# A change to a kernel

A Trainium2 kernel in Tile. Each change is traced through the code before it is run; then its result is given, and at the end why.

## The inputs

From the reference program:

~~~python
D_MODEL = 1024
BATCH = 1
SEQ = 256
DEPTH = 2
HEAD_DIM = 64
N_HEADS = D_MODEL // HEAD_DIM
MOBA_HEADS = N_HEADS // 2
DIL_HEADS = N_HEADS - MOBA_HEADS
MOBA_BLOCK = 256
MOBA_TOPK = 3
MOBA_QCHUNK = 16
DIL_PAIRS = ((128, 1), (512, 4), (2048, 16))
DIL_BLOCK = 128
NSA_HEADS = N_HEADS
NSA_GROUPS = 4
NSA_HPG = NSA_HEADS // NSA_GROUPS
NSA_CMP_LEN = 32
NSA_CMP_STRIDE = 16
NSA_CMP_HIDDEN = 2 * HEAD_DIM
NSA_SEL_BLOCK = 64
NSA_SEL_TOPN = 16
NSA_WINDOW = 512
NSA_WIN_BLOCK = 128
NSA_QCHUNK = 32
NSA_FORCE = 1.0e6
REL_BUCKETS = 32
REL_MAX_DIST = 2048
FFN_HIDDEN = -((-8 * D_MODEL) // (3 * 256)) * 256
PLE_DIM = 256
N_EVEN = (DEPTH + 1) // 2
N_ODD = DEPTH // 2
RMS_EPS = 1e-6
ATTN_SCALE = HEAD_DIM ** -0.5
F32 = jnp.float32
kernel_name = 'hybrid_moba_dilated_nsa_block'
~~~

The reference program's inputs, by name, type and shape:

~~~text
x: float32 [1, 256, 1024]
p: float32 [2, 1, 256, 256]
rel_bias: float32 [32, 16]
norm_mix: float32 [2, 1024]
norm_ffn: float32 [2, 1024]
norm_ple: float32 [2, 1024]
w_ffn_gate: float32 [2, 1024, 2816]
w_ffn_up: float32 [2, 1024, 2816]
w_ffn_down: float32 [2, 2816, 1024]
w_ple_proj: float32 [2, 256, 1024]
w_ple_gate: float32 [2, 1024, 1024]
w_in_ab: float32 [1, 1024, 3072]
w_out_ab: float32 [1, 1024, 1024]
qn_moba: float32 [1, 64]
kn_moba: float32 [1, 64]
qn_dil: float32 [1, 64]
kn_dil: float32 [1, 64]
w_in_nsa: float32 [1, 1024, 2608]
w_out_nsa: float32 [1, 1024, 1024]
qn_nsa: float32 [1, 64]
kn_cmp: float32 [1, 64]
kn_slc: float32 [1, 64]
kn_win: float32 [1, 64]
cmp_k_pos: float32 [1, 32, 64]
cmp_k_w1: float32 [1, 2048, 128]
cmp_k_b1: float32 [1, 128]
cmp_k_w2: float32 [1, 128, 64]
cmp_k_b2: float32 [1, 64]
cmp_v_pos: float32 [1, 32, 64]
cmp_v_w1: float32 [1, 2048, 128]
cmp_v_b1: float32 [1, 128]
cmp_v_w2: float32 [1, 128, 64]
cmp_v_b2: float32 [1, 64]
~~~

## The kernel

This version passes the check below. Parts that the changes do not touch are left out, as marked.

~~~python
import math
from collections import deque
from contextlib import ExitStack
import numpy as np
import concourse.bass as bass
import concourse.tile as tile
from concourse import mybir
from concourse._compat import with_exitstack
F32 = mybir.dt.float32
F32R = mybir.dt.float32r
I32 = mybir.dt.int32
AF = mybir.ActivationFunctionType
OP = mybir.AluOpType
AX = mybir.AxisListType
S, D, F, HD, NH = 256, 1024, 2816, 64, 16
NEG = -1.0e30
EPS = 1e-6
C_GAIN = 0
C_QK = 48
C_G = 56
C_POS = 0
C_B1 = 32
C_B2K = 160
C_B2V = 224
C_TC = 288
C_ALL = 768
OUT = (1024, 256)
KN = {'stF': 7.12, 'stP': 6.0, 'st0': 1.48, 'st1': 11.0, 'sq': 3, 'LSb': 2, 'warm': 4, 'spF': 6.77, 'spP': 5.23, 'burst': 6, 'prep0': 2.6, 'prep1': 2.0, 'qk': 11.39, 'qk2': 12.0, 'qk3': 9.53, 'qk4': 13.44, 'ev': 0.63, 'gap0': 1.54, 'gap1': 2.4, 'LB0': 7.35, 'LB1': 7.66, 'LC': 2.13, 'hT': 5.0, 'cmp': 12.0, 'c0': 3.11, 'c1': 4.07, 'c2': 9.0, 'ns': 'PPVV', 'lop': 2, 'ptd': 1, 'pb': 1}
@with_exitstack
def trunk(ctx: ExitStack, tc: tile.TileContext, a, out):
    nc = tc.nc
    PS = bass.MemoryType.PSUM
    fix = ctx.enter_context(tc.tile_pool(name="fix", bufs=1))
    wp = ctx.enter_context(tc.tile_pool(name="wp", bufs=1))
    wk = ctx.enter_context(tc.tile_pool(name="wk", bufs=1))
    ps = ctx.enter_context(tc.tile_pool(name="ps", bufs=1, space=PS))
    ctx.enter_context(tc.manual_schedule(engines={mybir.EngineType.PE, mybir.EngineType.SP}))
    NRAW, NHI, NLO = 6, 4, 4
    LD, LS = 5, 2
    hg = fix.tile([128, C_G + 8 * S], F32, name="h")
    gains, h = hg[:, 0:C_G], hg[:, C_G:].rearrange("p (k s) -> p k s", s=S)
    X, XH, XL = [None, None], [None, None], [None, None]
    def new_x(i):
        X[i] = fix.tile([128, 8, 2, S], F32R, tag=f"x{i}", name=f"x{i}")
        XH[i], XL[i] = X[i][:, :, 0, :], X[i][:, :, 1, :]
    def big(i, dt):
        return fix.tile([128, (16, 16, 12)[i] * S], dt, tag=f"big{i}", name=f"big{i}")
    pp = fix.tile([128, 8, S], F32, name="pp")
    rhb = fix.tile([128, S], F32, name="rhb")
    rfb = fix.tile([128, S], F32, name="rfb")
    ones = fix.tile([128, 2], F32, name="ones")
    cst = fix.tile([128, C_ALL], F32, name="cst")
    ident = fix.tile([128, 128], F32, name="ident")
    px = fix.tile([128, 2, 2, S], F32R, name="px")
    pth, ptl = px[:, :, 0, :], px[:, :, 1, :]
    def acc_tile(n):
        return ps.tile([128, 512], F32, tag="acc", name=n, bufs=4)
    def st_tile(n):
        return ps.tile([128, 512], F32, tag="st", name=n, bufs=4)
    def wk_tile(n, shape=(128, 512)):
        return wk.tile(list(shape), F32, tag="wk", name=n, bufs=7)
    def small(n, shape, dt=F32):
        return wk.tile(list(shape), dt, tag="sm_" + n, name=n, bufs=4)
    units = []
    l1_units = []
    def plan(name, w, k0, nk, c0, N):
        pieces = [(c0, N)] if isinstance(c0, int) else c0
        rows = w[k0 * 128:(k0 + nk) * 128].rearrange("(k p) n -> p k n", p=128)
        units.append((name, [(rows[:, :, c:c + n], n) for c, n in pieces], nk, sum(n for _, n in pieces)))
    raws, his, los = {}, {}, {}
    ws = {"next": 0, "ld": 0, "sp": 0}
    def emit_load():
        i = ws["ld"]
        if i >= len(units):
            return
        _, aps, nk, N = units[i]
        r = wp.tile([128, 1024], F32, tag="raw", name="raw", bufs=NRAW)
        raws[i] = r
        c = 0
        for ap, n in aps:
            nc.sync.dma_start(out=r[:, :nk * N].rearrange("p (k n) -> p k n", k=nk)[:, :, c:c + n], in_=ap)
            c += n
        ws["ld"] += 1
    def emit_split():
# ... lines 85 to 89 left out
        hi = wp.tile([128, 1024], F32R, tag="hi", name="hi", bufs=NHI)
        lo = wp.tile([128, 1024], F32R, tag="lo", name="lo", bufs=NLO)
        n = nk * N
        m = N if i < 3 else n
        if KN["lop"] and i in l1_units and i % KN["lop"] == 0:
            m = n // 2
        for x in range(0, n, m):
            nc.scalar.activation(hi[:, x:x + m], r[:, x:x + m], AF.Copy)
            e = nc.gpsimd if KN["lop"] and x and i in l1_units and i % KN["lop"] == 0 else nc.vector
            e.tensor_tensor(lo[:, x:x + m], r[:, x:x + m], hi[:, x:x + m].bitcast(F32), op=OP.subtract)
        his[i], los[i] = hi, lo
        ws["sp"] += 1
    side = []
    clk = [0.0]
    ev = {}
    def mm(o, l, r, start, stop):
        n, m = int(np.prod(r.shape[1:])), l.shape[-1]
        f = 1.0 if l.dtype == F32R else 4.0
        clk[0] += f * max(n, m) / 2400 * (0.56 if m == 64 or l.shape[0] == 64 else 1.0)
        nc.tensor.matmul(o, l, r, start=start, stop=stop)
    def tr(o, i, idn=None):
        clk[0] += 0.109
        nc.tensor.transpose(o, i, ident if idn is None else idn)
    def side_step():
        for e in side:
            if e[1] <= clk[0]:
                try:
                    e[1] = clk[0] + next(e[0])
                except StopIteration:
                    side.remove(e)
                return True
        return False
    def tick():
        for _ in range(KN["burst"]):
            if not side_step():
                return
    def until(cond):
        n = 0
        while not cond():
            n += 1
            assert n < 20000, "stuck"
            if not side_step():
                t = min([e[1] for e in side] + [clk[0] + 0.2])
                stalls.append((clk[0], t - clk[0]))
                clk[0] = max(clk[0] + 0.01, t)
    stalls = []
    def drain(*gs):
        until(lambda: not any(e[0] in gs for e in side) if gs else not side)
    def push(g, delay=0.0):
        side.append([g, clk[0] + delay])
        return g
    def seq(*gs):
        for g in gs:
            yield from g
    def happened(name):
        return name in ev and ev[name] <= clk[0]
    def take(name, n):
        i = ws["next"]
        ks = []
        while ws["ld"] < min(i + n + LD, len(units)):
            emit_load()
        while ws["sp"] < min(i + n + (LS if n == 1 else KN["LSb"]), len(units)):
            emit_split()
        for u in range(i, i + n):
# ... lines 154 to 160 left out
    def mm_unit(name, accs, xh, xl, kx, first, last):
        early = ws["next"] < 5
        ks, N = take(name, 1)
        for k, (hi, lo) in enumerate(ks):
            if early:
                for n, (x, w) in enumerate(((xh, hi), (xl, hi), (xh, lo))):
                    for t in range(2):
                        mm(accs[t][:, :N], x[:, kx + k, t * 128:(t + 1) * 128], w, first and k == 0 and n == 0, False)
                tick()
                continue
            for t in range(2):
                sh = xh[:, kx + k, t * 128:(t + 1) * 128]
                sl = xl[:, kx + k, t * 128:(t + 1) * 128]
                o = accs[t][:, :N]
                mm(o, sh, hi, first and k == 0, False)
                mm(o, sh, lo, False, False)
                mm(o, sl, hi, False, last and k == len(ks) - 1)
            tick()
    def wide(tiles):
        return [(t, None) for t in tiles]
    def packed(tiles):
        return [(t, c) for t in tiles for c in (0, S)]
    def block_step(ks, k, b, blk, x, kx, start, stop, part=None):
        hi, lo = (w[:, b * 128:(b + 1) * 128] for w in ks[k])
        both = x(kx + k) if callable(x) else x[:, kx + k]
        t, c = blk
        o = t[:, S:2 * S] if c is None else t[:, c:c + S]
        if part != "lo":
            if c is None:
                mm(t[:, 0:2 * S], hi, both.rearrange("p e s -> p (e s)"), start, False)
            else:
                mm(o, hi, both[:, 0, :], start and c == 0, False)
                mm(o, hi, both[:, 1, :], False, False)
        if part != "hi":
            mm(o, lo, both[:, 0, :], False, stop)
    def mm_units_t(name, n, blks, x, kx, first, last):
        ks, N = take(name, n)
# ... lines 198 to 201 left out
        for i in range(0, len(order), run):
            for part in ("hi", "lo") if any(blks[b][1] is None for _, b in order[i:i + run]) else (None,):
                for k, b in order[i:i + run]:
                    p = part if blks[b][1] is None else None
                    if p or part != "hi":
# ... lines 207 to 209 left out
                        if n % 4 == 0:
                            tick()
    def plan4(name, w, k0, c0, N=512):
        plan(name, w, k0, 2, c0, N)
        plan(name, w, k0 + 2, 2, c0, N)
    def plan_pair(name, w, c0, c1, N=512):
        plan4(name, w, 0, c0, N)
        plan4(name, w, 0, c1, N)
        plan4(name, w, 4, c0, N)
        plan4(name, w, 4, c1, N)
    def plan_out(w):
        for k in range(0, 8, 2):
            for c in range(2):
                plan("out", w, k, 2, c * 512, 512)
# ... lines 224 to 257 left out
    KSKW, VSG, VW = [(1536, 256), (2048, 256)], [(1792, 256), (2560, 48)], 2304
    for k in (0, 4):
        plan4("in", w_nsa, k, 1024)
        plan4("in", w_nsa, k, KSKW)
    for c0, N in ((0, 512), (VSG, 304), (VW, 256), (512, 512)):
        plan4("in", w_nsa, 0, c0, N)
        plan4("in", w_nsa, 4, c0, N)
    for c in range(2):
        plan("pp", a["w_ple_proj"][1], 0, 2, c * 512, 512)
# ... lines 267 to 269 left out
    def load_x(k, n):
        x0, x1 = C_G + k * S if k else 0, C_G + (k + n) * S
        nc.sync.dma_start(out=hg[:, x0:x1], in_=a["gx"][:, x0:x1])
    load_x(0, 1)
    warm = wk_tile("warm")
    nc.vector.memset(ones, 1.0)
    nc.vector.memset(warm, 0.0)
    def keep_busy(n):
        w = st_tile("w")
        for _ in range(n):
            mm(w[:, 0:256], warm[:, 0:128], warm[:, 0:256], start=True, stop=True)
    keep_busy(KN["warm"])
    nc.scalar.activation(rhb[:, 0:2], ones, AF.Tanh)
    emit_load()
# ... lines 284 to 291 left out
    while ws["ld"] < LD:
        emit_load()
    nc.gpsimd.memset(ident, 0.0)
    nc.gpsimd.affine_select(out=ident, in_=ident, pattern=[[-1, 128]], compare_op=OP.not_equal, fill=1.0,
                            base=0, channel_multiplier=1)
    def load_tb(tb, i):
        nc.sync.dma_start(out=tb[:, 4 * i:4 * i + 4], in_=a["tb"][:, 4 * i:4 * i + 4])
    def rsqrt(x, shape, n, P=128):
        y, t = small("rs_y" + n, shape), small("rs_t" + n, shape)
        if P < 128:
            y, t = y[:P, 0:1], t[:P, 0:1]
        nc.vector.tensor_scalar(t.bitcast(I32), x.bitcast(I32), 1, None, op0=OP.logical_shift_right)
        nc.vector.tensor_scalar(y.bitcast(I32), t.bitcast(I32), -1.0, float(0x5F3759DF), op0=OP.mult, op1=OP.add)
        for _ in range(3):
            nc.gpsimd.tensor_tensor(t, y, y, op=OP.mult)
            nc.gpsimd.tensor_tensor(t, t, x, op=OP.mult)
            nc.gpsimd.tensor_scalar(t, t, -0.5, 1.5, op0=OP.mult, op1=OP.add)
            nc.gpsimd.tensor_tensor(y, t, y, op=OP.mult)
        return y
    st = {}
    def two(x, i):
        return x[:, 2 * i:2 * i + 2, :].rearrange("p k s -> p (k s)")
    def norm_k(k, slot, gi):
        if k == 0:
            new_x(slot)
        xh, xl = XH[slot], XL[slot]
        g = gains[:, C_GAIN + gi * 8 + k:C_GAIN + gi * 8 + k + 1]
        nc.scalar.activation(xh[:, k, :], h[:, k, :], AF.Identity, scale=g)
        nc.vector.scalar_tensor_tensor(xl[:, k, :], h[:, k, :], g, xh[:, k, :].bitcast(F32),
                                       op0=OP.mult, op1=OP.subtract)
    def squares(i):
        if i == 0:
            st["sum"] = wk.tile([128, 512], F32, tag="sum", name="sum", bufs=1)
            nc.scalar.activation(st["sum"], two(h, 0), AF.Square)
        else:
            j = wk_tile("sqj")
            nc.scalar.activation(j, two(h, i), AF.Square)
            e = nc.gpsimd if i < KN["sq"] else nc.vector
            e.tensor_tensor(st["sum"], st["sum"], j, op=OP.add)
    def norm_bank(i, slot, gi):
        norm_k(2 * i, slot, gi)
        norm_k(2 * i + 1, slot, gi)
        squares(i)
# ... lines 335 to 356 left out
    def qk_comb(srcs, nh, mul):
        ssq = small("ssq", (128, 2, nh))
        for t in range(2):
            sq = wk_tile("sq")
            nc.scalar.activation(sq[:, :nh * 64], srcs[t], AF.Square)
            nc.vector.tensor_reduce(ssq[:, t], sq[:, :nh * 64].rearrange("p (h d) -> p h d", d=64),
                                    axis=AX.X, op=OP.add)
        e = small("qe", (128, 2))
        nc.vector.tensor_scalar(e, st["ms"], EPS * mul, None, op0=OP.mult)
        w = small("qw", (128, 2, nh))
        nc.vector.scalar_tensor_tensor(w, ssq, mul / 64.0, e[:, :, None].to_broadcast([128, 2, nh]), op0=OP.mult, op1=OP.add)
        return rsqrt(w, (128, 2, nh), "q")
    def qk_norm(srcs, mul):
        comb = qk_comb(srcs, 8, mul)
        res = []
        for t in range(2):
            q = wk_tile("qn")
            nc.vector.tensor_tensor(q.rearrange("p (h d) -> p h d", d=64),
                                    srcs[t].rearrange("p (h d) -> p h d", d=64),
                                    comb[:, t, :, None].to_broadcast([128, 8, 64]), op=OP.mult)
            res.append(q)
        return res
    def qk_transpose(qn, dst, gcol):
        g = gains[:, C_QK + gcol:C_QK + gcol + 1]
        for b in range(2):
            p = st_tile("qps")
            for q in range(2):
                for t in range(2):
                    tr(p[:, q * 256 + t * 128:q * 256 + (t + 1) * 128],
                                        qn[t][:, (2 * b + q) * 128:(2 * b + q + 1) * 128], ident)
            nc.scalar.activation(dst[:, 2 * b:2 * b + 2], p.rearrange("p (a s) -> p a s", a=2), AF.Identity, scale=g)
            yield KN["ev"] if b else 0.0
    def o_evac(o, slot, pr):
        nc.scalar.activation(XH[slot][:, pr, :], o[:, :S], AF.Copy)
        nc.vector.tensor_tensor(XL[slot][:, pr, :], o[:, :S], XH[slot][:, pr, :].bitcast(F32), op=OP.subtract)
    def neg_scores(dst, s, bias, nm):
        nc.vector.tensor_tensor_reduce(out=dst, in0=s, in1=bias, scale=-1.0, scalar=3.0e38, op0=OP.add, op1=OP.min,
                                       accum_out=nm)
    def ple_proj(l):
        for c in range(2):
            accs = [acc_tile("pa") for _ in range(2)]
            mm_units_t("pp", 1, packed(accs), px, 0, True, True)
            for b in range(2):
                nc.scalar.activation(two(pp, 2 * c + b), accs[b], AF.Copy, scale=0.5)
    def load_p(l):
        p = wk_tile("ptr")
        nc.sync.dma_start(out=p.rearrange("p (k s) -> p k s", k=2), in_=a["pt"][l].rearrange("(k p) s -> p k s", p=128))
        nc.scalar.activation(pth, p.rearrange("p (k s) -> p k s", k=2), AF.Copy)
        nc.vector.tensor_tensor(ptl, p.rearrange("p (k s) -> p k s", k=2), pth.bitcast(F32), op=OP.subtract)
    def add_h(accs, c, slot, gi):
        for b in range(2):
            hs = two(h, 2 * c + b)
            nc.vector.tensor_tensor(hs, accs[b], hs, op=OP.add)
            norm_bank(2 * c + b, slot, gi)
    def mm4(name, accs, slot, k0, first, last):
        mm_unit(name, accs, XH[slot], XL[slot], k0, first, False)
        mm_unit(name, accs, XH[slot], XL[slot], k0 + 2, False, last)
    def mt4(name, blks, slot, k0, first, last):
        if last:
            mm_units_t(name, 2, blks, X[slot], k0, first, True)
        else:
            mm_units_t(name, 1, blks, X[slot], k0, first, False)
            mm_units_t(name, 1, blks, X[slot], k0 + 2, False, False)
    def out_proj(slot, gi):
        c0 = [acc_tile("oc0") for _ in range(2)]
        c1 = [acc_tile("oc1") for _ in range(2)]
        for k in range(0, 8, 2):
            until(lambda: happened(f"o{k + 1}"))
            for c, accs in enumerate((c0, c1)):
                mm_units_t("out", 1, packed(accs), X[slot], k, k == 0, k == 6)
                if k == 6:
                    add_h(accs, c, 1 - slot, gi)
        push(norm_stats(KN["spF"]), KN["stF"])
        for i in range(8):
            del ev[f"o{i}"]
    def rh2():
        return rhb[:, None, :].to_broadcast([128, 2, S])
    def r2():
        return rfb[:, None, :].to_broadcast([128, 2, S])
    def v2(x):
        return x.rearrange("p (b s) -> p b s", b=2)
    def add_wide(blks, c, slot, gi):
        for b, (t, _) in enumerate(blks):
            hs = h[:, 4 * c + b, :]
            for e in range(2):
                nc.vector.tensor_tensor(hs, t[:, e * S:(e + 1) * S], hs, op=OP.add)
            if b % 2:
                norm_bank(2 * c + b // 2, slot, gi)
    def halves(dst, blk):
        t, _ = blk
        nc.scalar.activation(dst, t[:, S:2 * S], AF.Copy)
        nc.vector.tensor_tensor(dst, t[:, 0:S], dst, op=OP.add)
    def ffn(l, slot):
        nslot = 1 - slot
        hh = [big(i, F32R).rearrange("p (f e s) -> p f e s", e=2, s=S) for i in range(3)]
        def hh_pair(f, e):
            return hh[f // 8][:, f % 8:f % 8 + 2, e, :]
        def hh_both(f):
            return hh[f // 8][:, f % 8]
        def summed(blks, i, n):
            if blks[2 * i][1] is not None:
                return blks[2 * i][0]
            x = wk_tile(n)
            for e in range(2):
                halves(x[:, e * S:(e + 1) * S], blks[2 * i + e])
            return x
        def gate_evac(g):
            res = []
            for i in range(len(g) // 2):
                x = summed(g, i, "gs")
                y, th = wk_tile("y"), wk_tile("th")
                nc.vector.tensor_tensor(v2(y), v2(x), rh2(), op=OP.mult)
                nc.scalar.activation(th, y, AF.Tanh)
                nc.vector.scalar_tensor_tensor(th, th, 1.0, y, op0=OP.add, op1=OP.mult)
                nc.gpsimd.tensor_tensor(v2(th), v2(th), r2(), op=OP.mult)
                res.append(th)
            return res
        def up_evac(u, ga, f):
            for i, y in enumerate(ga):
                hi, lo = hh_pair(2 * f, 0), hh_pair(2 * f, 1)
                x = summed(u, i, "us")
                if u[2 * i][1] is None:
                    nc.gpsimd.tensor_tensor(y, x, y, op=OP.mult)
                else:
                    nc.vector.tensor_tensor(y, x, y, op=OP.mult)
                nc.scalar.activation(hi, v2(y), AF.Copy)
                nc.vector.tensor_tensor(lo, v2(y), hi.bitcast(F32), op=OP.subtract)
                f += 1
# ... lines 485 to 507 left out
        for c in range(2):
# ... lines 509 to 512 left out
            add_wide(accs, c, nslot, 4 + l)
        push(norm_stats(KN["spP"]), KN["stP"])
    def ple(l, slot, last):
        c0 = [acc_tile("pc0") for _ in range(2)]
        mt4("pg", packed(c0), slot, 0, True, False)
        mt4("pg", packed(c0), slot, 4, False, True)
        def evac(v, k, n):
            th = wk_tile("pth")[:, 0:n * S]
            tv, hs, ps = (x.rearrange("p (b s) -> p b s", s=S) if x is th else x[:, k:k + n, :] for x in (th, h, pp))
            nc.vector.tensor_tensor(tv, v.rearrange("p (b s) -> p b s", s=S), rhb[:, None, :].to_broadcast([128, n, S]), op=OP.mult)
            nc.scalar.activation(th, th, AF.Tanh)
            nc.vector.scalar_tensor_tensor(tv, tv, 1.0, ps, op0=OP.add, op1=OP.mult)
            nc.vector.tensor_tensor(hs, tv, hs, op=OP.add)
            if last:
                nc.sync.dma_start(out=out.rearrange("(k p) s -> p k s", p=128)[:, k:k + n, :], in_=hs)
            else:
                norm_bank(k // 2, 1 - slot, l + 1)
        c1 = packed([acc_tile("pc1") for _ in range(2)])
        for half in range(2):
            ks, _ = take("pg", 2)
            for b in range(4):
                if half == 0 and b == KN["pb"]:
                    drain()
                    for i in range(2):
                        evac(c0[i], 2 * i, 2)
                if half == 0 and b == 3 and last:
                    c1[3] = (acc_tile("pc1"), 0)
                for k in range(4):
                    block_step(ks, k, b, c1[b], X[slot], 4 * half, half == 0 and k == 0,
                               half == 1 and k == 3 and (b == 3 or c1[b + 1][0] is not c1[b][0]))
                tick()
        evac(c1[0][0], 4, 2)
        if last:
            for b in (2, 3):
                evac(c1[b][0][:, 0:S], 4 + b, 1)
        else:
            evac(c1[2][0], 6, 2)
            push(norm_stats(0), KN["st1"])
    def attend(n, A, B, C, gap, lb, p0, ready=(), pb=3, ptb=4, per_pt=1, per_a=1):
        tA, tB, k = [], [], 0
        while 2 * k < n:
            now = clk[0]
            if len(tB) >= 2 * k + 2 and now >= tB[2 * k + 1] + KN["LC"] and all(happened(n) for n in ready):
                C(k)
                ev[f"o{p0 + k}"] = clk[0] + 0.8
                k += 1
                yield 0.0
            elif len(tB) < len(tA) and now >= tA[len(tB)] + lb and (len(tB) - 2 * k) // per_pt < ptb:
                B(len(tB))
                tB.append(clk[0])
                yield 0.0
            elif len(tA) < n and len(tA) - len(tB) <= (pb - 1) * per_a and (not tA or now >= tA[-1] + gap * per_a):
                A(len(tA) // per_a)
                tA += [clk[0] + 0.5 * KN["gap0"] * i for i in range(per_a)]
                yield 0.0
            else:
                yield 0.15
    big0, big1, big2 = (big(i, F32) for i in range(3))
    qT = big0[:, 0:2048].rearrange("p (a s) -> p a s", s=S)
    kT = big0[:, 2048:4096].rearrange("p (a s) -> p a s", s=S)
    TB = big1.rearrange("p (h j) -> p h j", h=16)
    V = [big2[:, x:x + 1024].rearrange("p (t d) -> p t d", t=2) for x in (0, 1024)]
# ... lines 575 to 582 left out
    v0 = [acc_tile("v") for _ in range(2)]
    q0 = [acc_tile("q") for _ in range(2)]
    mm_unit("in", v0, XH[0], XL[0], 0, True, False)
    mm_unit("in", v0, XH[0], XL[0], 1, False, False)
# ... lines 587 to 590 left out
    for i in range(4):
        squares(i)
    mm4("in", q0, 0, 0, True, False)
    def attn0(h0):
        stt = {}
        cuts = ((0, 128), (128, 384))
        def A(k):
            pr = h0 // 2 + k
            s = [st_tile("s") for _ in range(2)]
            for t, (x0, x1) in enumerate(cuts):
                for e in range(2):
                    o = slice(64 * e, 64 * e + 64)
                    mm(s[e][:, x0:x1], qT[o, pr, t * 128:(t + 1) * 128], kT[o, pr, 0:x1 - x0], start=True, stop=True)
            p = wk.tile([128, 2, 384], F32, tag="p", name="p0", bufs=3)
            nm, l, r = small("nm", (128, 4)), small("l", (128, 4)), small("rl", (128, 4))
# ... lines 606 to 608 left out
            for e, x0, x1, n in parts:
                nc.scalar.activation(p[:, e, x0:x1], p[:, e, x0:x1], AF.Exp, bias=nm[:, n:n + 1], scale=-1.0,
                                     accum_out=l[:, n:n + 1])
            nc.vector.reciprocal(r, l)
# ... lines 613 to 616 left out
        def B(i):
            p = stt.pop(("p", i))
            t = st_tile("t")
            for b in range(3):
                tr(t[:, b * 128:(b + 1) * 128], p[:, b * 128:(b + 1) * 128], ident)
            if i % 2 == 0:
                stt["pt", i // 2] = wk.tile([128, 2, 384], F32, tag="pt", name="pt", bufs=4)
            nc.scalar.activation(stt["pt", i // 2][:, i % 2, :], t[:, 0:384], AF.Copy)
        def C(k):
            pt = stt.pop(("pt", k))
            o = ps.tile([128, 512], F32, tag="st", name="o", bufs=4)
            v = V[h0 // 8]
            for t, (x0, x1) in enumerate(((0, 256), (256, 384))):
                for e in range(2):
                    mm(o[64 * e:64 * e + 64, 128 * t:256], v[:, t, (2 * k + e) * 64:(2 * k + e + 1) * 64],
                                     pt[:, e, x0:x1], start=t == 0, stop=t == 1)
            o_evac(o, 1, h0 // 2 + k)
        return A, B, C
    def in_chunk(N=512):
        accs = [acc_tile("ic") for _ in range(2)]
        mm4("in", accs, 0, 0, True, False)
        mm4("in", accs, 0, 4, False, True)
        return accs
    def v_evac(accs, i):
        for t in range(2):
            nc.scalar.activation(V[i][:, t, :], accs[t], AF.Identity, scale=st["r"][:, t:t + 1])
    push(norm_stats(0), KN["st0"])
    mm4("in", v0, 0, 4, False, True)
    drain()
    v_evac(v0, 0)
    lc = wk_tile("lc")[:, 0:256]
    def dil_bias(i):
        load_tb(TB, i)
        for k in range(4 * i, 4 * i + 4, 2):
            nc.gpsimd.tensor_tensor(TB[:, k:k + 2, :], TB[:, k:k + 2, :], lc[:, None, :].to_broadcast([128, 2, 256]), op=OP.add)
    mm4("in", q0, 0, 4, False, True)
    push(qk_transpose(qk_norm(q0, 64.0), qT[:, 0:4], 0), KN["qk"])
    new_x(1)
    load_tb(TB, 0)
    load_tb(TB, 1)
    nc.sync.dma_start(out=lc, in_=a["lc"])
    push(seq(qk_transpose(qk_norm(in_chunk(), 1.0), kT[:, 0:4], 1), attend(8, *attn0(0), KN["gap0"], KN["LB0"], 0, per_pt=2, per_a=2)), KN["qk"])
    push(qk_transpose(qk_norm(in_chunk(), 64.0), qT[:, 4:8], 2), KN["qk2"])
    dil_bias(2)
    dil_bias(3)
    load_p(0)
    push(seq(qk_transpose(qk_norm(in_chunk(), 1.0), kT[:, 4:8], 3),
             attend(8, *attn0(8), KN["gap0"], KN["LB0"], 4, ready=("v1",), per_pt=2, per_a=2)), KN["qk2"])
    v_evac(in_chunk(), 1)
    ev["v1"] = clk[0] + 1.0
    ple_proj(0)
    load_p(1)
    out_proj(1, 2)
    ffn(0, 0)
    ple(0, 1, False)
    QS = big(0, F32R).rearrange("p (h s) -> p h s", s=S)
    KK = big(1, F32R).rearrange("p (e g b s) -> p e g b s", e=2, g=4, b=2)
    big2 = big(2, F32)
    VV = big2[:, 0:1024].rearrange("p (t b d) -> p t b d", t=2, b=2)
    PC = big2[:, 1024:1536].rearrange("p (t h c) -> p t h c", t=2, h=8)
    KCV = big2[:, 1536:2560].rearrange("p (t d) -> p t d", t=2)
    PCT = big2[:, 1536:2560].rearrange("p (g s) -> p g s", g=4)
    VC = big2[:, 2560:2816].rearrange("p (g d) -> p g d", g=4)
    G = big2[:, 2816:2912].rearrange("p (t h b) -> p t h b", t=2, h=16)
    KCT = fix.tile([128, 4, 2, 16], F32R, name="kct")
    TB = []
    def load_tb1():
        t = wk.tile([128, 2, 256], F32, tag="tb", name="tb", bufs=4)
        nc.sync.dma_start(out=t, in_=a["tb"][:, 2 * len(TB):2 * len(TB) + 2])
        TB.append(t)
    w1 = fix.tile([128, 2, 16, 128], F32, tag="x1", name="w1")
    w1 = [w1[:, i] for i in range(2)]
    w2 = fix.tile([128, 2, 64], F32, name="w2")
    cD = [acc_tile("cD") for _ in range(2)]
    cA = [acc_tile("cA") for _ in range(2)]
    nc.sync.dma_start(out=cst, in_=a["cst"])
    for i in range(4):
        load_tb1()
    nc.sync.dma_start(out=w2[:, 0, :], in_=a["cmp_k_w2"][0])
    nc.sync.dma_start(out=w2[:, 1, :], in_=a["cmp_v_w2"][0])
    nc.sync.dma_start(out=w1[0], in_=a["cmp_k_w1"][0].rearrange("(j p) n -> p j n", p=128))
    nc.sync.dma_start(out=w1[1], in_=a["cmp_v_w1"][0].rearrange("(j p) n -> p j n", p=128))
    mm4("in", cD, 0, 0, True, False)
    mm4("in", cA, 0, 0, True, False)
    def norm_twice(accs, mul):
        comb = qk_comb(accs, 8, mul)
        res = []
        for b in range(2):
            for t in range(2):
                q = wk_tile("qn")
                src = accs[t][:, b * 256:b * 256 + 256].rearrange("p (h d) -> p h d", d=64)
                nc.vector.tensor_tensor(q.rearrange("p (h e d) -> p h e d", e=2, d=64),
                                        src[:, :, None, :].to_broadcast([128, 4, 2, 64]),
                                        comb[:, t, 4 * b:4 * b + 4, None, None].to_broadcast([128, 4, 2, 64]), op=OP.mult)
                res.append(q)
        return res
    def split_t(qn, h, gcol, hi, lo_at, lo):
        p = st_tile("qps")
        for e in range(2):
            for t in range(2):
                tr(p[:, e * 256 + t * 128:e * 256 + (t + 1) * 128],
                   qn[2 * (h // 4) + t][:, (h % 4 + e) * 128:(h % 4 + e) * 128 + 128])
        g = gains[:, C_QK + gcol:C_QK + gcol + 1]
        pv = p.rearrange("p (e s) -> p e s", e=2)
        nc.scalar.activation(hi, pv, AF.Identity, scale=g)
        nc.vector.scalar_tensor_tensor(lo, pv[lo_at:], g[lo_at:], hi[lo_at:].bitcast(F32), op0=OP.mult, op1=OP.subtract)
    def k_split(accs):
        kn = norm_twice(accs, 1.0)
        def gen():
            for h in range(0, 8, 2):
                br, g = h // 4, h % 4
                split_t(kn, h, 5 + br, KK[:, 0, g:g + 2, br, :], 0, KK[:, 1, g:g + 2, br, :])
                yield KN["ev"] if g else 0.0
        return gen()
    def q_split(accs, h0):
        qn = norm_twice(accs, 64.0)
        def gen():
            for h in range(0, 8, 2):
                dst = QS[:, h0 + h:h0 + h + 2, :]
                split_t(qn, h, 4, dst, 64, dst[64:])
                yield KN["ev"] if h % 4 else 0.0
        return gen()
    def compress():
        bts, blk = [], []
        for e in range(2):
            p = st_tile("btp")
            for g in range(4):
                for i in range(2):
                    for par in range(2):
                        mm(p[par * 64:par * 64 + 64, g * 128 + 64 * i:g * 128 + 64 * i + 64],
                                         KCV[:, i, e * 256 + g * 64:e * 256 + g * 64 + 64], ident[:, par::2],
                                         start=True, stop=True)
                yield 0.0
            bt = wk_tile("bt")
            nc.scalar.activation(bt, p, AF.Copy)
            bts.append(bt)
            for jj in range(2):
                bk = wk.tile([128, 768], F32, tag="pt", name="blk", bufs=4)
                bv = bk[:, 0:512].rearrange("p (j c) -> p j c", c=64)
                src = bass.AP(tensor=bt.tensor, offset=bt.offset + 8 * jj, ap=[bt.ap[0], [1, 8], [128, 4], [8, 15]])
                pos = cst[:, C_POS + 16 * e + 8 * jj:C_POS + 16 * e + 8 * jj + 8]
                nc.vector.memset(bv[:, :, 60:64], 0.0)
                for g in range(4):
                    srcg = bass.AP(tensor=bt.tensor, offset=bt.offset + 8 * jj + 128 * g, ap=[bt.ap[0], [1, 8], [8, 15]])
                    nc.vector.tensor_tensor(bv[:, :, g * 15:g * 15 + 15], srcg,
                                            pos[:, :, None].to_broadcast([128, 8, 15]), op=OP.add)
                blk.append(bv)
            yield 0.0
        yield KN["c0"]
        hp = st_tile("hid")
        for j in range(16):
            for e in range(2):
                mm(hp[64 * e:64 * e + 64, 0:128], blk[2 * e + j // 8][:, j % 8, :], w1[e][:, j, :],
                                 start=j == 0, stop=j == 15)
            if j % 4 == 3:
                yield 0.0
        w = wk_tile("gel")
        z, y, t = w[:, 0:128], w[:, 128:256], w[:, 256:384]
        nc.vector.tensor_tensor(z, hp[:, 0:128], cst[:, C_B1:C_B1 + 128], op=OP.add)
        nc.scalar.activation(y, z, AF.Square)
        nc.vector.tensor_scalar(y, y, 0.044715, 1.0, op0=OP.mult, op1=OP.add)
        nc.vector.tensor_tensor(y, y, z, op=OP.mult)
        nc.scalar.activation(t, y, AF.Tanh, scale=math.sqrt(2.0 / math.pi))
        nc.vector.scalar_tensor_tensor(y, t, 1.0, z, op0=OP.add, op1=OP.mult)
        yield KN["c1"]
        p = st_tile("atp")
        tr(p[:, 0:128], y, ident)
        atk = wk_tile("atk")
        atv = wk_tile("atv")
        atvv = atv.rearrange("p (g r c) -> p g r c", g=4, r=4)
        nc.gpsimd.memset(atv, 0.0)
        nc.scalar.activation(atk[:, 0:64], p[:, 0:64], AF.Copy)
        for g in range(4):
            nc.vector.tensor_copy(atvv[:, g, :, 0:15], p[:, 64 + g * 15:79 + g * 15][:, None, :].to_broadcast([128, 4, 15]))
        yield 1.5
        p = st_tile("kcp")
        mm(p[0:64, 256:320], atk[:, 0:64], w2[:, 0, :], start=True, stop=True)
        for g in range(4):
            mm(p[:, g * 64:(g + 1) * 64], atv[:, g * 128:(g + 1) * 128], w2[:, 1, :], start=True, stop=True)
        kc = wk_tile("kc")
        ksum = small("ksum", (128, 2))
        nc.vector.scalar_tensor_tensor(kc[0:64, 0:64], p[0:64, 256:320], 0.5, cst[0:64, C_B2K:C_B2K + 64], op0=OP.mult, op1=OP.add)
        for g in range(4):
            nc.vector.scalar_tensor_tensor(VC[:, g, :], p[:, g * 64:(g + 1) * 64], 0.5, cst[:, C_B2V:C_B2V + 64], op0=OP.mult, op1=OP.add)
        nc.scalar.activation(kc[0:64, 128:192], kc[0:64, 0:64], AF.Square, accum_out=ksum[0:64, 0:1])
        nc.vector.tensor_scalar(ksum[0:64, 0:1], ksum[0:64, 0:1], 1.0 / 64, EPS, op0=OP.mult, op1=OP.add)
        r = rsqrt(ksum[0:64, 0:1], (128, 2), "k", 64)
        nc.vector.tensor_scalar(kc[0:64, 256:384].rearrange("p (e d) -> p e d", e=2),
                                kc[0:64, 0:64][:, None, :].to_broadcast([64, 2, 64]), r, None, op0=OP.mult)
        yield KN["c2"]
        p = st_tile("kct")
        tr(p[:, 0:64], kc[0:64, 256:384], ident[0:64, 0:64])
        g = gains[:, C_QK + 7:C_QK + 8]
        pv = bass.AP(tensor=p.tensor, offset=p.offset, ap=[p.ap[0], [15, 4], [1, 16]])
        nc.scalar.activation(KCT[:, :, 0, :], pv, AF.Identity, scale=g)
        nc.vector.scalar_tensor_tensor(KCT[:, :, 1, :], pv, g, KCT[:, :, 0, :].bitcast(F32), op0=OP.mult, op1=OP.subtract)
        ev["kc"] = clk[0] + 0.8
    def cmp_scores(b):
        if b == 0:
            nc.gpsimd.memset(PC, 0.0)
        p = st_tile("cs")
        pv = p.rearrange("p (t h e c) -> p t h e c", t=2, h=8, e=2)
        for i in range(8):
            hd = 8 * b + i
            for t in range(2):
                mm(pv[:, t, i], QS[:, hd, t * 128:(t + 1) * 128], KCT[:, hd // 4], start=True, stop=True)
        w = wk_tile("csw")
        sc = w[:, 0:240].rearrange("p (t h c) -> p t h c", t=2, h=8)
        m, l = small("cm", (128, 2, 8)), small("cl", (128, 2, 8))
        tcv = cst[:, C_TC:C_TC + 480].rearrange("p (t h c) -> p t h c", t=2, h=16)
        nc.vector.tensor_tensor(sc, pv[:, :, :, 0, 0:15], tcv[:, :, 8 * b:8 * b + 8, :], op=OP.add)
        nc.vector.tensor_tensor(sc, pv[:, :, :, 1, 0:15], sc, op=OP.add)
        nc.vector.tensor_reduce(m, sc, axis=AX.X, op=OP.max)
        nc.vector.tensor_scalar(m, m, -1.0e20, None, op0=OP.max)
        nc.vector.tensor_tensor(sc, sc, m[:, :, :, None].to_broadcast([128, 2, 8, 15]), op=OP.subtract)
        nc.scalar.activation(w[:, 0:240], w[:, 0:240], AF.Exp)
        nc.vector.tensor_reduce(l, sc, axis=AX.X, op=OP.add)
        nc.vector.scalar_tensor_tensor(l, l, 0.0, l, op0=OP.is_equal, op1=OP.add)
        nc.vector.reciprocal(l, l)
        nc.vector.tensor_tensor(l, l, G[:, :, 8 * b:8 * b + 8, 0], op=OP.mult)
        for t in range(2):
            nc.vector.tensor_tensor(PC[:, t, :, 0:15], sc[:, t], l[:, t, :, None].to_broadcast([128, 8, 15]), op=OP.mult)
        yield KN["cmp"]
        p = st_tile("pcp")
        for q in range(2):
            for t in range(2):
                tr(p[:, q * 256 + t * 128:q * 256 + (t + 1) * 128],
                                    PC[:, t, 4 * q:4 * q + 4, :].rearrange("p h c -> p (h c)"), ident)
        nc.scalar.activation(PCT[:, 2 * b:2 * b + 2, :], p.rearrange("p (a s) -> p a s", a=2), AF.Copy)
        ev[f"cmp{b}"] = clk[0] + 0.8
    def attn1(h0):
        stt = {}
        cuts = ((0, 128), (128, 256), (256, 512), (512, 768))
        def A(i):
            hd = h0 + i
            g = hd // 4
            s0, s1 = st_tile("s0"), st_tile("s1")
            for e in range(2):
                mm(s0[:, 0:256], QS[:, hd, 0:128], KK[:, e, g, :, 0:128], start=e == 0, stop=e == 1)
            for e in range(2):
                mm(s1, QS[:, hd, 128:256], KK[:, e, g], start=e == 0, stop=e == 1)
            p = wk.tile([128, 768], F32, tag="p", name="p1", bufs=3)
            nm, l, r = small("nm", (128, 4)), small("l", (128, 4)), small("rl", (128, 4))
            for n, (x0, x1) in enumerate(cuts):
                src = s0[:, x0:x1] if n < 2 else s1[:, x0 - 256:x1 - 256]
                neg_scores(p[:, x0:x1], src, TB[hd // 2][:, hd % 2, 256 - (x1 - x0):256], nm[:, n:n + 1])
            if hd % 2 and len(TB) < 8:
                load_tb1()
            for n, (x0, x1) in enumerate(cuts):
                nc.scalar.activation(p[:, x0:x1], p[:, x0:x1], AF.Exp, bias=nm[:, n:n + 1], scale=-1.0,
                                     accum_out=l[:, n:n + 1])
            nc.vector.reciprocal(r, l)
            nc.vector.tensor_tensor(r.rearrange("p (t b) -> p t b", t=2), r.rearrange("p (t b) -> p t b", t=2), G[:, :, hd, 1:3], op=OP.mult)
            for n, (x0, x1) in enumerate(cuts):
                if KN["ns"][n] == "A":
                    nc.scalar.activation(p[:, x0:x1], p[:, x0:x1], AF.Copy, scale=r[:, n:n + 1])
                    continue
                e = nc.gpsimd if KN["ns"][n] == "P" else nc.vector
                e.tensor_scalar(p[:, x0:x1], p[:, x0:x1], r[:, n:n + 1], None, op0=OP.mult)
            stt["p", i] = p
        def B(i):
            p = stt.pop(("p", i))
            pt = wk.tile([128, 2, 384], F32, tag="pt", name="pt1", bufs=4)
            for br in range(2):
                t = st_tile("t")
                for b, x in enumerate((128 * br, 256 + 256 * br, 384 + 256 * br)):
                    tr(t[:, b * 128:(b + 1) * 128], p[:, x:x + 128], ident)
                if (2 * i + br) % 4 < KN["ptd"]:
                    nc.vector.tensor_copy(pt[:, br, :], t[:, 0:384])
                else:
                    nc.scalar.activation(pt[:, br, :], t[:, 0:384], AF.Copy)
            stt["pt", i] = pt
        def C(k):
            pts = [stt.pop(("pt", 2 * k + e)) for e in range(2)]
            o = ps.tile([128, 512], F32, tag="st", name="o", bufs=4)
            g = (h0 + 2 * k) // 4
            for e in range(2):
                j = (2 * k + e) % 4
                mm(o[64 * e:64 * e + 64, 0:256], VC[32 * j:32 * j + 15, g, :],
                                 PCT[32 * j:32 * j + 15, g, :], start=True, stop=False)
            for br in range(2):
                for t, (x0, x1) in enumerate(((0, 256), (256, 384))):
                    for e in range(2):
                        mm(o[64 * e:64 * e + 64, 128 * t:256], VV[:, t, br, g * 64:(g + 1) * 64],
                                         pts[e][:, br, x0:x1], start=False, stop=br == 1 and t == 1)
            o_evac(o, 1, h0 // 2 + k)
        return A, B, C
    mm4("in", cD, 0, 4, False, True)
    drain()
    for t in range(2):
        nc.scalar.activation(KCV[:, t, :], cD[t], AF.Identity, scale=st["r"][:, t:t + 1])
    push(compress(), 1.5)
    mm4("in", cA, 0, 4, False, True)
    ks = [push(k_split(cA), KN["qk3"])]
    q0 = push(q_split(in_chunk(), 0), KN["qk3"])
    cB = in_chunk()
    for t in range(2):
        nc.scalar.activation(VV[:, t, 0, :], cB[t][:, 0:256], AF.Identity, scale=st["r"][:, t:t + 1])
        gt = G[:, t].rearrange("p h b -> p (h b)")
        nc.scalar.activation(gt, cB[t][:, 256:304], AF.Tanh, scale=st["rh"][:, t:t + 1])
        nc.vector.tensor_scalar(gt, gt, 0.5, 0.5, op0=OP.mult, op1=OP.add)
    def after(names, gs):
        while not all(happened(n) for n in names) or any(e[0] in gs for e in side):
            yield 0.15
    new_x(1)
    push(seq(after(["kc"], [q0]), cmp_scores(0)))
    push(seq(after([], [q0] + ks), attend(8, *attn1(0), KN["gap1"], KN["LB1"], 0, ready=("cmp0", "vw"))))
    cC = in_chunk()
    for t in range(2):
        nc.scalar.activation(VV[:, t, 1, :], cC[t][:, 0:256], AF.Identity, scale=st["r"][:, t:t + 1])
    ev["vw"] = clk[0] + 1.0
    q1 = push(q_split(in_chunk(), 8), KN["qk4"])
    push(seq(after([], [q1]), cmp_scores(1)))
    push(seq(after(["o3"], [q1]), attend(8, *attn1(8), KN["gap1"], KN["LB1"], 4, ready=("cmp1",))))
    ple_proj(1)
    out_proj(1, 3)
    ffn(1, 0)
    ple(1, 1, True)
    if KN.get("dbg"):
        print("est", clk[0], "stalls", sum(x[1] for x in stalls), [(round(a, 1), round(b, 1)) for a, b in stalls if b > 0.3])
def _bucket(d):
    d = np.asarray(d)
    n = np.maximum(d, 0)
    nf = np.maximum(n, 1).astype(np.float32)
    big = 16 + (np.log(nf / np.float32(16)) / np.float32(math.log(128.0)) * np.float32(16)).astype(np.int32)
    b = np.where(n < 16, n, np.minimum(big, 31))
    return np.where(d < 0, 32, b)
def _lay_out(inp):
    f = np.float32
    a = {k: np.ascontiguousarray(inp[k]) for k in _DIRECT}
    a["pt"] = np.ascontiguousarray(np.asarray(inp["p"])[:, 0].transpose(0, 2, 1))
    tab = np.concatenate([np.asarray(inp["rel_bias"]), np.full((1, NH), NEG, f)], axis=0)
    p, j = np.arange(128)[:, None], np.arange(256)[None, :]
    dist = 128 + p - j
    a["tb"] = np.ascontiguousarray(tab[_bucket(dist)].transpose(0, 2, 1))
    cst, gains = np.zeros((128, C_ALL), f), np.zeros((128, C_G), f)
    for i, n in enumerate(("norm_mix", "norm_ffn", "norm_ple")):
# ... lines 954 to 956 left out
    for i, n in enumerate(("qn_moba", "kn_moba", "qn_dil", "kn_dil", "qn_nsa", "kn_slc", "kn_win", "kn_cmp")):
        gains[:, C_QK + i] = np.tile(np.asarray(inp[n])[0], 2)
# ... lines 959 to 967 left out
    mult = ((dist <= 128).astype(np.int32) + (dist % 4 == 0) + (dist % 16 == 0)) * (dist >= 0)
# ... lines 969 to 973 left out
_DIRECT = ["w_ffn_gate", "w_ffn_up", "w_ffn_down", "w_ple_proj", "w_ple_gate", "w_in_ab", "w_out_ab",
           "w_in_nsa", "w_out_nsa", "cmp_k_w1", "cmp_k_w2", "cmp_v_w1", "cmp_v_w2"]
def kernel(**inputs):
# ... lines 977 to 981 left out
    for n, v in lay.items():
        arrays[f"in_{n}_dram"] = v
        aps[n] = nc.dram_tensor(f"in_{n}_dram", v.shape, mybir.dt.from_np(v.dtype), kind="ExternalInput").ap()
    out = nc.dram_tensor("out_0_dram", (D, S), F32, kind="ExternalOutput").ap()
# ... lines 986 to 990 left out
~~~

## The check

Each version is built for the chip and then run in the instruction-level simulator with its race detector on. The run must end, and the outputs must be finite and agree with the reference within bounds. A version can fail by a data race, a semaphore race, a deadlock, NaN or inf, wrong values, a read of memory that it has not written, or a refusal by the build. The simulator fills memory that was never written with NaN and refuses most reads of bytes that still belong to an earlier tile. Tile gives a tile its slot at its first write; tiles of one tag take their slots in the order in which the code first writes them, while other ready work may be reordered; a deadlock over slots is found when the kernel is built. The race detector takes semaphore waits and drains, with what follows from them, as order. Queue order serves between TensorE's matmuls and transposes, except in the row-tile case below; on another engine it does not order a compute instruction's write after an earlier compute instruction's read, whatever the distance. It also counts as data races, when nothing orders them, two engines on one PSUM bank and 32-partition quadrant, reads included; two matmuls from different row tiles of one tiling mode into one bank and quadrant; and two Pool instructions in which different Q7 cores both read or both write the same 16 partitions, the cores being counted from each operand's start partition. A wait on an engine's compute instruction covers its earlier compute instructions. Most reads of SBUF or PSUM bytes last written under another tensor's name are refused, padding included.

## Change 1, to the kernel above

~~~diff
--- before.py
+++ after.py
@@ -25,7 +25,7 @@
 C_TC = 288
 C_ALL = 768
 OUT = (1024, 256)
-KN = {'stF': 7.12, 'stP': 6.0, 'st0': 1.48, 'st1': 11.0, 'sq': 3, 'LSb': 2, 'warm': 4, 'spF': 6.77, 'spP': 5.23, 'burst': 6, 'prep0': 2.6, 'prep1': 2.0, 'qk': 11.39, 'qk2': 12.0, 'qk3': 9.53, 'qk4': 13.44, 'ev': 0.63, 'gap0': 1.54, 'gap1': 2.4, 'LB0': 7.35, 'LB1': 7.66, 'LC': 2.13, 'hT': 5.0, 'cmp': 12.0, 'c0': 3.11, 'c1': 4.07, 'c2': 9.0, 'ns': 'PPVV', 'lop': 2, 'ptd': 1, 'pb': 1}
+KN = {'stF': 7.12, 'stP': 6.0, 'st0': 1.48, 'st1': 11.0, 'sq': 3, 'LSb': 2, 'warm': 4, 'spF': 6.77, 'spP': 5.23, 'burst': 6, 'prep0': 2.6, 'prep1': 2.0, 'qk': 11.39, 'qk2': 12.0, 'qk3': 9.53, 'qk4': 13.44, 'ev': 0.63, 'gap0': 1.54, 'gap1': 2.4, 'LB0': 7.35, 'LB1': 7.66, 'LC': 2.13, 'hT': 5.0, 'cmp': 12.0, 'ev1': 1.5, 'c0': 4.0, 'c00': 0.5, 'c1': 4.5, 'c2': 9.0, 'ns': 'PPVV', 'lop': 2, 'ptd': 1, 'pb': 1}
 @with_exitstack
 def trunk(ctx: ExitStack, tc: tile.TileContext, a, out):
     nc = tc.nc
@@ -673,6 +673,7 @@
     KK = big(1, F32R).rearrange("p (e g b s) -> p e g b s", e=2, g=4, b=2)
     big2 = big(2, F32)
     VV = big2[:, 0:1024].rearrange("p (t b d) -> p t b d", t=2, b=2)
+    btc, cmc = big2[:, 0:1024], big2[:, 1024:1536]
     PC = big2[:, 1024:1536].rearrange("p (t h c) -> p t h c", t=2, h=8)
     KCV = big2[:, 1536:2560].rearrange("p (t d) -> p t d", t=2)
     PCT = big2[:, 1536:2560].rearrange("p (g s) -> p g s", g=4)
@@ -736,7 +737,7 @@
                 split_t(qn, h, 4, dst, 64, dst[64:])
                 yield KN["ev"] if h % 4 else 0.0
         return gen()
-    def compress():
+    def compress(idr):
         bts, blk = [], []
         for e in range(2):
             p = st_tile("btp")
@@ -744,10 +745,10 @@
                 for i in range(2):
                     for par in range(2):
                         mm(p[par * 64:par * 64 + 64, g * 128 + 64 * i:g * 128 + 64 * i + 64],
-                                         KCV[:, i, e * 256 + g * 64:e * 256 + g * 64 + 64], ident[:, par::2],
+                                         KCV[:, i, e * 256 + g * 64:e * 256 + g * 64 + 64], idr[:, i, par::2],
                                          start=True, stop=True)
                 yield 0.0
-            bt = wk_tile("bt")
+            bt = btc[:, 512 * e:512 * e + 512]
             nc.scalar.activation(bt, p, AF.Copy)
             bts.append(bt)
             for jj in range(2):
@@ -770,7 +771,7 @@
                                  start=j == 0, stop=j == 15)
             if j % 4 == 3:
                 yield 0.0
-        w = wk_tile("gel")
+        w = cmc
         z, y, t = w[:, 0:128], w[:, 128:256], w[:, 256:384]
         nc.vector.tensor_tensor(z, hp[:, 0:128], cst[:, C_B1:C_B1 + 128], op=OP.add)
         nc.scalar.activation(y, z, AF.Square)
@@ -778,13 +779,14 @@
         nc.vector.tensor_tensor(y, y, z, op=OP.mult)
         nc.scalar.activation(t, y, AF.Tanh, scale=math.sqrt(2.0 / math.pi))
         nc.vector.scalar_tensor_tensor(y, t, 1.0, z, op0=OP.add, op1=OP.mult)
+        atv = wk.tile([128, 768], F32, tag="p", name="at", bufs=3)
+        atk = atv[:, 512:576]
+        atv = atv[:, 0:512]
+        atvv = atv.rearrange("p (g r c) -> p g r c", g=4, r=4)
+        nc.gpsimd.memset(atv, 0.0)
         yield KN["c1"]
         p = st_tile("atp")
         tr(p[:, 0:128], y, ident)
-        atk = wk_tile("atk")
-        atv = wk_tile("atv")
-        atvv = atv.rearrange("p (g r c) -> p g r c", g=4, r=4)
-        nc.gpsimd.memset(atv, 0.0)
         nc.scalar.activation(atk[:, 0:64], p[:, 0:64], AF.Copy)
         for g in range(4):
             nc.vector.tensor_copy(atvv[:, g, :, 0:15], p[:, 64 + g * 15:79 + g * 15][:, None, :].to_broadcast([128, 4, 15]))
@@ -793,7 +795,7 @@
         mm(p[0:64, 256:320], atk[:, 0:64], w2[:, 0, :], start=True, stop=True)
         for g in range(4):
             mm(p[:, g * 64:(g + 1) * 64], atv[:, g * 128:(g + 1) * 128], w2[:, 1, :], start=True, stop=True)
-        kc = wk_tile("kc")
+        kc = cmc
         ksum = small("ksum", (128, 2))
         nc.vector.scalar_tensor_tensor(kc[0:64, 0:64], p[0:64, 256:320], 0.5, cst[0:64, C_B2K:C_B2K + 64], op0=OP.mult, op1=OP.add)
         for g in range(4):
@@ -852,7 +854,7 @@
             g = hd // 4
             s0, s1 = st_tile("s0"), st_tile("s1")
             for e in range(2):
-                mm(s0[:, 0:256], QS[:, hd, 0:128], KK[:, e, g, :, 0:128], start=e == 0, stop=e == 1)
+                mm(s0[:, 0:256], QS[64*e:64*e+64, hd, 0:128], KK[64*e:64*e+64, e, g, :, 0:128], start=e == 0, stop=e == 1)
             for e in range(2):
                 mm(s1, QS[:, hd, 128:256], KK[:, e, g], start=e == 0, stop=e == 1)
             p = wk.tile([128, 768], F32, tag="p", name="p1", bufs=3)
@@ -902,11 +904,14 @@
             o_evac(o, 1, h0 // 2 + k)
         return A, B, C
     mm4("in", cD, 0, 4, False, True)
+    for t in range(2):
+        nc.scalar.activation(KCV[:, t, :], cD[t], AF.Copy)
     drain()
+    idr = cmc[:, 0:256].rearrange("p (t s) -> p t s", t=2)
     for t in range(2):
-        nc.scalar.activation(KCV[:, t, :], cD[t], AF.Identity, scale=st["r"][:, t:t + 1])
-    push(compress(), 1.5)
+        nc.gpsimd.tensor_scalar(idr[:, t], ident, st["r"][:, t:t + 1], None, op0=OP.mult)
     mm4("in", cA, 0, 4, False, True)
+    push(compress(idr), KN["c00"])
     ks = [push(k_split(cA), KN["qk3"])]
     q0 = push(q_split(in_chunk(), 0), KN["qk3"])
     cB = in_chunk()
@@ -918,15 +923,17 @@
     def after(names, gs):
         while not all(happened(n) for n in names) or any(e[0] in gs for e in side):
             yield 0.15
+    def wait(us):
+        yield us
     new_x(1)
-    push(seq(after(["kc"], [q0]), cmp_scores(0)))
+    push(seq(after(["kc"], [q0]), wait(KN["ev1"]), cmp_scores(0)))
     push(seq(after([], [q0] + ks), attend(8, *attn1(0), KN["gap1"], KN["LB1"], 0, ready=("cmp0", "vw"))))
     cC = in_chunk()
     for t in range(2):
         nc.scalar.activation(VV[:, t, 1, :], cC[t][:, 0:256], AF.Identity, scale=st["r"][:, t:t + 1])
     ev["vw"] = clk[0] + 1.0
     q1 = push(q_split(in_chunk(), 8), KN["qk4"])
-    push(seq(after([], [q1]), cmp_scores(1)))
+    push(seq(after([], [q1]), wait(KN["ev1"]), cmp_scores(1)))
     push(seq(after(["o3"], [q1]), attend(8, *attn1(8), KN["gap1"], KN["LB1"], 4, ready=("cmp1",))))
     ple_proj(1)
     out_proj(1, 3)
~~~

### Trace

Step 1. The hunks, in order.
- `KN`: adds `ev1` 1.5 and `c00` 0.5; `c0` becomes 4.0 and `c1` 4.5. These are generator delays only.
- `btc, cmc = big2[:, 0:1024], big2[:, 1024:1536]`: views over the bytes of `VV` and `PC`.
- `compress(idr)`: the identity operand becomes `idr[:, i, par::2]`; `bt` moves from tag `wk` to `btc`.
- `w = cmc` replaces the `gel` tile.
- `atv`/`atk` move from two `wk` tiles into one [128, 768] tile of tag `p` (bufs 3), and the memset moves ahead of `yield KN["c1"]`.
- `kc = cmc` replaces a `wk` tile.
- `attn1.A`: the two `s0` matmuls take partitions `64*e:64*e+64` of `QS` and `KK`.
- `KCV` is evacuated unscaled before `drain()`; `idr` is built on Pool in `cmc[:, 0:256]`; `compress` is pushed after the second `cA` group.
- `wait(us)` is placed before both `cmp_scores` calls.

Step 2. `btc` against `VV`: could `VV` be written before `bt` is read? For e = 0, `bt` is big2 columns 0:512; for e = 1, 512:1024. The four `tensor_tensor` reads per `jj` are traced in the same generator step as the `activation(bt, p, AF.Copy)`. There are about ten steps, and after the initial 0.5 their yields are 0.0. The `VV[:, t, 0, :]` write comes only after two further `in_chunk()` calls, each eight k-steps of six matmuls (about 0.21 each by `mm`'s own clock, near 10 in all). So the `bt` accesses are traced first, and the `VV` write becomes a tracked write-after-read on one tile. Every column of `bt` is written by the full 512-wide copy. The name is `big2` on both sides, so no bytes change tensor. Closed.

Step 3. `cmc` has four users: `idr` (0:256), then `z, y, t` (0:384), then `kc` (0:64, 128:192, 256:384 on 64 partitions), then `PC`. Is each dead when the next writes? The last `idr` read is in the e = 1 `btp` loop, before `yield KN["c0"]`; `z` is written after the `hp` loop. `y` is last read by `tr(p[:, 0:128], y, ident)`, and `kc` is written after `yield 1.5`. The last `kc` read is the `kct` transpose, ahead of `ev["kc"]`; `cmp_scores(0)` memsets `PC` only behind `after(["kc"], [q0])`. The trace order is right at each handover, so dependency tracking closes it. The columns of `kc` that are read are all written first.

Step 4. `idr` arithmetic. `ident[:, par::2]` selected tokens; the evacuation used to scale token row p by `r[p, t]`. Now `KCV` is raw and `idr[p, t, s] = r[p, t] * ident[p, s]`, so the product over p gives `KCV[p] * r[p]` at s = p. That is the same value. `idr` and `KCV` are both views of a float32 tile, hence of one dtype, and `idr[:, i, par::2]` has 64 columns as before. Pool reads SBUF only, with a [128, 1] scalar. `st["r"]` is read after `drain()`; its writer is in the omitted `norm_stats`, but the old scaling read it at the same point. Closed.

Step 5. The `at` tile shares tag `p`, with three slots. Could `p1` tiles hold all of them while `C` waits on `cmp0`, which needs `at`? `at` is first written by the memset about 0.5 + 4.0 plus the `hp` steps after the push. `attend(8, *attn1(0), ...)` waits on `after([], [q0] + ks)`, and `q0` is pushed only after an `in_chunk()` and delayed by 9.53. So `at` is written well before the first `p1`, and its last readers, the `kcp` matmuls, need no later `p`. No cycle. The size is 768 floats, equal to `p0` and `p1`; `atk` 512:576 is written in full before `mm(p[0:64, 256:320], atk[:, 0:64], ...)`.

Step 6. Early evacuation of `KCV` before `drain()`: does it clobber something still needed? `KCV` covers big2 columns 1536:2560, previously the FFN's third block. Those FFN reads are traced long before, and the new copies depend only on `cD`, which the preceding `mm4` finished. Fine.

Step 7. The `s0` matmuls:
`mm(s0[:, 0:256], QS[64*e:64*e+64, hd, 0:128], KK[64*e:64*e+64, e, g, :, 0:128], start=e == 0, stop=e == 1)`.
Take i = 0, hd = 0, g = 0. For e = 0 the operands start at partition 0 with K = 64, so row tile 0. For e = 1 they start at partition 64 with K = 64, so row tile 64. M is 128 in both, so both are in the same 64-row mode. The output is the same `s0[:, 0:256]`: one bank, all four quadrants, the same bytes. Is there an order between them? TensorE has only queue order here. The Trainium skill's PSUM page says different row tiles may not access one bank at the same time, that software must keep them apart, and that such writes raise the collision or give wrong sums. Tile adds no semaphore between two TensorE instructions in this case. Nothing is traced between the two calls: the loop body is just `mm`, and PE is under `manual_schedule`. A wait on the writers of `QS` or `KK` before e = 1 would not cover the e = 0 matmul. The pair recurs at i = 3 and i = 7, and in `attn1(8)`.

Step 8. Contrast inside the same code: `attn0.A` also uses partitions `64*e`, but writes `s[e]`, one bank per row tile. In `attn1.C` the small `VC[32 * j...]` matmuls come from different row tiles but write `o[64 * e:64 * e + 64]`, disjoint quadrants. Only the new `s0` pair shares bank and quadrant.

Step 9. The values of the same lines. `split_t` leaves q hi in partitions 0:64 and q lo in 64:128 (`lo_at` 64, `dst[64:]`), while `KK[:, 0]` is k hi and `KK[:, 1]` is k lo, duplicated on both halves. The old sum was (qhi + qlo)·khi + (qhi + qlo)·klo. The new one is qhi·khi + qlo·klo, which drops both cross terms. That costs precision in the first 128 queries' scores; whether it crosses the bounds cannot be read off the page.

Step 10. `wait` yields one delay and ends; the shifted `cmp_scores` stays behind `kc` and ahead of `cmp0`. Harmless.

Step 11. Weighing. The buffer moves close. The `s0` pair is an unordered write pair from two row tiles into one bank and quadrant, present on every schedule and met during the run at the first layer-1 head; the dropped cross terms would show only when outputs are compared. The forecast is a data race in PSUM.

Verdict before the run: it fails with a data race (chance of passing: 3 in 100).

### Result

The version failed with a data race.

~~~text
PsumBankConflict: PSUM bank conflict (core 0): PE WRITE(s0_4310) and the earlier PE WRITE(s0_4310) both use PSUM bank 3, partitions 0-31, and nothing orders them: the earlier instruction is PE instruction #2287 and engine PE is only synchronized with PE instructions through #2265. PSUM collision: two Tensor Engine matmuls from different row tiles (stationary operands at SBUF partitions 0 and 64, tiling mode 64x128) write the same PSUM bank quadrant (partitions 0-127 and 0-127) without ordering. The PE array runs different row tiles of one tiling mode concurrently; on trn2 this is NRT error 1004 (PSUM_COLLISION) at 4 or more fp32 columns per matmul and silently wrong sums at 1-2 columns.
Prior Instruction I-4312 :  PE Matmult wait:S[DVE_49]>=476 out=[dt.float32@s0_4310_set:[[512, 128], [1, 256]]] in=[dt.float32r@big1_3618_set:[[4096, 64], [256, 2], [1, 128]], dt.float32r@big0_3617_set:[[4096, 64], [1, 128]]] start_tensor_calc=True stop_tensor_calc=False tile_size=(64, 128) tile_position=(0, 0) 
Current Instruction I-4313 :  PE Matmult out=[dt.float32@s0_4310_set:[[512, 128], [1, 256]]] in=[dt.float32r@big1_3618_set+264192:[[4096, 64], [256, 2], [1, 128]], dt.float32r@big0_3617_set+262144:[[4096, 64], [1, 128]]] start_tensor_calc=False stop_tensor_calc=True tile_size=(64, 128) tile_position=(64, 0)  update:S[PE_49]+=2
~~~

## Trying a fix

Step 7 found this fault: I-4312 at tile_position (0, 0) and I-4313 at (64, 0) both write s0_4310, bank 3, unordered. A repair must put both matmuls on one row tile; full rows also restore the cross terms of step 9, which merely splitting banks would not.

~~~diff
--- before.py
+++ after.py
@@ -855,5 +855,5 @@
             s0, s1 = st_tile("s0"), st_tile("s1")
             for e in range(2):
-                mm(s0[:, 0:256], QS[64*e:64*e+64, hd, 0:128], KK[64*e:64*e+64, e, g, :, 0:128], start=e == 0, stop=e == 1)
+                mm(s0[:, 0:256], QS[:, hd, 0:128], KK[:, e, g, :, 0:128], start=e == 0, stop=e == 1)
             for e in range(2):
                 mm(s1, QS[:, hd, 128:256], KK[:, e, g], start=e == 0, stop=e == 1)
~~~

Both s0 matmuls now contract all 128 partitions, as the s1 pair does, so queue order suffices and all four partial products return. The clk estimate per head grows, which may shift where side generators are traced; no tile or slot count changes. What the race could still hide is a fault in the reused big2 columns or the tag p tile, but their handovers are traced in order. A pass is likely. Chance of passing: 92 in 100.

The patched version passed the check.

The pass confirms the cure: the `s0` pair no longer writes from two row tiles. It gives up that line's half-height contraction and keeps the other hunks, which no run tested one by one; the patched version was not run on a chip. "A repair must put both matmuls on one row tile" is too strong: a bank per row tile, as in `attn0.A`, would also end the race, though not restore the lost products.

## Why change 1 failed

The Trainium skill's PSUM page gives the deciding rule: different row tiles may not access one PSUM bank at the same time, and software has to keep them apart. Before the change both matmuls used all 128 rows, so they shared one row tile and queue order protected them. A chip is harmed by the split too: that page measured error 1004 at 4 or more fp32 columns per matmul. This kernel was not run on one.

The trace in hindsight. Step 7 decided it, and the message bears it out.

One figure in step 2 is off: 0.21 per matmul and near 10 in all hold for the first `in_chunk()`, of 512 columns, but the units of `cB` are 304 columns wide, about 0.13 per matmul and near 6 in all. The order that step 2 derives is unaffected. Step 7 names i = 0, 3 and 7, but the pair occurs at every i.

Step 9's second fault holds in the code. The patched version does not have it, since its full-height operands restore both cross terms. Whether their loss alone would exceed the bounds was not run.

The patched version keeps every other edit, so under this check its pass bears out steps 2, 3, 5 and 6 on `btc`, `cmc`, the `at` slot and the early `KCV`, taken together. Step 4 rested partly on the left-out `norm_stats` for `st["r"]`.

To carry over. When a change slices a matmul's contraction partitions, work out each matmul's row tile and check whether two different row tiles of one tiling mode write one PSUM bank and quadrant, at whatever columns, with nothing but queue order between them. Check as well which products of the hi and lo halves the slices still form.
